# A change to a kernel

A Trainium2 kernel in raw Bass. Each change is traced through the code before it is run; then its result is given, and at the end why.

## The inputs

From the reference program:

~~~python
D_MODEL = 1024
BATCH = 1
SEQ = 256
DEPTH = 2
D_FF = 2816
FFN_HALF = 0.5
DN_HEAD_DIM = 128
DN_HEADS = D_MODEL // 128
DN_WIDTH = DN_HEADS * DN_HEAD_DIM
DN_CONV = 4
DN_CHUNK = 64
SB_HEAD_DIM = 128
SB_HEADS = D_MODEL // 128
SB_WIDTH = SB_HEADS * SB_HEAD_DIM
SB_BLOCK = 128
IN_SIZES = (3 * DN_WIDTH, DN_WIDTH, DN_HEADS, DN_HEADS, SB_WIDTH, SB_WIDTH, SB_WIDTH, D_MODEL, D_MODEL)
N_IN = 4 * DN_WIDTH + 2 * DN_HEADS + 3 * SB_WIDTH + 2 * D_MODEL
RMS_EPS = 1e-6
L2_EPS = 1e-6
HEAD_DIM = 64
MLA_HEADS = 6
MLA_NOPE = 64
MLA_ROPE = 32
MLA_V = 64
MLA_Q_RANK = 256
MLA_KV_RANK = 128
ROPE_THETA = 10000.0
MLA_Q_BLOCK = 128
MOBA_HEADS = 6
MOBA_BLOCK = 256
MOBA_TOPK = 3
MOBA_Q_CHUNK = 32
DIL_PATTERNS = ((128, 1), (512, 4), (2048, 16))
DIL_GROUP_HEADS = 4
DIL_HEADS = DIL_GROUP_HEADS * len(DIL_PATTERNS)
N_ALIBI = DIL_HEADS + MOBA_HEADS
N_BRANCHES = 3
NORM_EPS = 1e-6
NEG_INF = -1e30
MLA_IN = MLA_Q_RANK + MLA_KV_RANK + MLA_ROPE
MLA_OUT = MLA_HEADS * MLA_V
def setup_inputs(seed=0):
    out = dict(first_inputs(seed))
    for name, value in second_inputs(seed + 1).items():
        if name != "x":
            out[name + "_2"] = value
    return out
def setup_inputs(seed=0):
    import zlib
    import numpy as np
    out = dict(_drawn_inputs(seed))
    spreads = {}
    factors = {'ffn1_norm_2': 8.0,
     'mix_norm_2': 8.0,
     'q_norm_2': 8.0,
     'kv_norm_2': 8.0,
     'ffn2_norm_2': 8.0,
     'final_norm_2': 5.171}
    for name, (base, spread) in spreads.items():
        noise = np.random.default_rng([zlib.crc32(name.encode()), seed]).standard_normal(out[name].shape)
        drawn = base * np.exp(spread * noise) if base else spread * noise
        out[name] = jnp.asarray(drawn.astype(out[name].dtype))
    for name, factor in factors.items():
        out[name] = (out[name] * factor).astype(out[name].dtype)
    return out
~~~

## The kernel

This version passes the check below. Parts that the changes do not touch are left out, as marked.

~~~python
from contextlib import ExitStack
import numpy as np
import concourse.bass as bass
from concourse import mybir
F32 = mybir.dt.float32
F32R = mybir.dt.float32r
ACT = mybir.ActivationFunctionType
ALU = mybir.AluOpType
AX = mybir.AxisListType
ds = bass.ds
P = 128
D = 1024
KC = D // P
T = 256
NT = T // P
F = 2816
LAYERS = 2
UNITS = F // 256
ITEM = 2048
RING = 3
# ... lines 21 to 23 left out
HEADS = 8
def const_table():
# ... lines 26 to 56 left out
    at, where = 0, {}
    for name, value in parts.items():
        where[name] = (at, at + value.shape[1])
# ... lines 60 to 68 left out
V_DN_OUT, V_SBQ, V_SBK, V_CONV = 0, 1, 2, 3
ROWS1 = V_CONV + 4 * 24
V_QN, V_KVN = 0, 2
ROWS2 = 3
BY_ROWS = ((0, 0), (0, 1), (1, 0), (1, 1))
BY_HALVES = ((0, 0), (1, 0), (0, 1), (1, 1))
# ... lines 75 to 89 left out
START = RING
class Phase:
    def __init__(self, base, loads, items, before):
        self.base, self.loads, self.items, self.before = base, list(loads), items, before
    def freed(self, j):
        if not isinstance(j, int) or j >= RING:
            return self.base + (j - 2 + START)
        former = max(i for i in range(self.before) if i % RING == j)
        return self.base + (former + 1 - self.before + START)
    def loaded(self, j):
        s = j % RING
        return 16 * (self.loads[s] + sum(copies(self.items[i][0]) for i in range(s, j + 1, RING)))
# ... lines 102 to 104 left out
def plan(first, second):
    out = []
    base0, loads0 = 0, [0] * RING
    for lists in (first, second):
        base, loads, phases = 0, [0] * RING, []
        for k, items in enumerate(lists):
            phases.append(Phase(base, loads, items, len(lists[k - 1])))
            loads, base = phases[-1].after(), base + len(items)
# ... lines 113 to 116 left out
def in_layer(block_plan, k, layer):
    phases, n, loads, base0, loads0 = block_plan
    p = phases[k]
    return Phase(layer * n + (base0 + p.base), [layer * loads[s] + (loads0[s] + p.loads[s]) for s in range(RING)],
                 p.items, p.before)
def build(nc, a, consts_dram, out_dram):
    where = const_table()[1]
    ncol = max(b for _, b in where.values())
    with ExitStack() as ctx:
        top = [(nc.sbuf_base + 63) // 64 * 64]
        def put(name, shape, dt=F32, at=None):
            here = top[0] if at is None else at
            t = nc.alloc_sbuf_tensor_at(name, [P] + shape, dt, offset=here)
            size = 4 * int(np.prod(shape))
            if at is None:
                top[0] = (here + size + 63) // 64 * 64
            assert here + size <= nc.sbuf_usable_end, (name, here + size, nc.sbuf_usable_end)
            return t
        x = put("x_tm", [NT, D])
        consts_at = top[0]
        consts = put("consts", [ncol])
        vecs = [put(f"vecs{b}", [LAYERS, n]) for b, n in enumerate((ROWS1, ROWS2))]
        gain_at = top[0]
        gain = put("gain_rows", [D])
        squares = put("square_sum", [4])
        mean_square = put("mean_square_part", [NT])
# ... lines 143 to 149 stand in the diff
        raw = [put(f"raw{s}", [ITEM]) for s in range(RING)]
        w_hi = [put(f"w_hi{s}", [ITEM], F32R) for s in range(RING)]
        w_lo = [put(f"w_lo{s}", [ITEM], F32R) for s in range(RING)]
        xn_at = top[0]
        xn_hi = put("xn_hi", [KC, T], F32R)
        xn_lo = put("xn_lo", [KC, T], F32R)
# ... lines 156 to 160 left out
        xg = put("x_gained", [4, 512], at=shared + 12288)
        squared = put("x_squared", [NT, D], at=shared + 20480)
        vrows = put("vrows", [4, P], at=shared + 28672)
        C = {k: consts[:, lo:hi] for k, (lo, hi) in where.items()}
        ident, ones = C["ident"], C["ones"]
        bank = [ctx.enter_context(nc.psum_tensor(f"bank{b}", [P, 512], F32)) for b in range(8)]
        pair = [b[:, :].rearrange("p (c t) -> p c t", c=2) for b in bank]
# ... lines 168 to 173 stand in the diff
        s_gain = sem("gain_loaded")
        s_xg = sem("x_times_gain")
        s_xT = sem("x_transposed")
        s_vT = sem("vecs_transposed")
        s_vecs = sem("vecs_ready")
        loaded = [sem(f"slot{s}_loaded") for s in range(RING)]
        s_hi = sem("item_hi")
        s_lo = sem("item_lo")
        s_used = sem("item_used")
# ... lines 183 to 186 left out
        s_root = sem("root_ready")
        s_rstd = sem("rstd_ready")
        s_xhi = sem("normed_hi")
        s_xlo = sem("normed_lo")
        s_gact = sem("gate_activated")
        s_gu = sem("gate_up_first_tokens")
        s_hid = [sem(f"hidden_ready{t}") for t in range(NT)]
        s_hT = sem("hidden_transposed")
# ... lines 195 to 200 stand in the diff
        plans = plan(first, second)
        blocks = range(2)
        n_gains, n_rest = 4 + 2, 3
        def norm_index(block, layer, k):
            return LAYERS * 3 * block + 3 * layer + k
        def ffn_index(block, layer, k):
            return LAYERS * 2 * block + 2 * layer + k
        last_norm = norm_index(2, 0, 0)
        b4 = [b[:, :].rearrange("p (h n) -> p h n", h=4) for b in bank]
# ... lines 210 to 217 left out
        def cols(w, at, n=256):
            return rows(w)[:, :, at:at + n] if isinstance(at, int) else rows(w)[:, :, ds(at, n)]
        def slot_view(t, k, n):
            return t[:, 0:k * n].rearrange("p (k n) -> p k n", k=k)
        def bring(sp, slot, dst, src, free=None):
            sp.lower_val(src.offset * 4)
            if free is not None:
                sp.wait_ge(s_lo, free)
            sp.dma_start(dst, src).then_inc(loaded[slot], 16)
        def split_hi(act, p, j):
            slot, n = j % RING, width(p.items[j][0])
            act.wait_ge(loaded[slot], p.loaded(j))
            act.wait_ge(s_used, p.freed(j))
            act.activation(w_hi[slot][:, 0:n], raw[slot][:, 0:n], ACT.Copy).then_inc(s_hi, 1)
        def split_lo(dve, p, j):
            slot, n = j % RING, width(p.items[j][0])
            dve.wait_ge(s_hi, p.base + (j + 1))
            dve.tensor_tensor(w_lo[slot][:, 0:n], raw[slot][:, 0:n], w_hi[slot][:, 0:n].bitcast(F32),
                              ALU.subtract).then_inc(s_lo, 1)
# ... lines 237 to 240 left out
        def first_tokens(pe, p, q):
            for t in range(NT):
                for j in range(2):
                    n = 128 if p.items[j][0] == "mv2" else 256
                    if t == 0:
                        pe.wait_ge(s_lo, p.base + (j + 1 + START))
# ... lines 247 to 254 left out
                    if t == 1:
                        mm.then_inc(s_used, 1)
# ... lines 257 to 264 left out
        def by_tiles(pe, p, j, out, in_hi, in_lo, ready, count):
            slot = j % RING
            pe.wait_ge(s_lo, p.base + (j + 1 + START))
            hi, lo = slot_view(w_hi[slot], KC, 256), slot_view(w_lo[slot], KC, 256)
            for kc in range(KC):
                if kc % 2 == 0:
                    pe.wait_ge(ready, count + (kc // 2 + 1))
# ... lines 272 to 274 left out
            mm.then_inc(s_used, 1)
        def tokens(pe, slot, out, in_hi, in_lo, k=KC, n=256, off=0):
            hi = slot_view(w_hi[slot][:, off:off + k * n], k, n)
            lo = slot_view(w_lo[slot][:, off:off + k * n], k, n)
            for t in range(NT):
                for kc in range(k):
                    mm = product(pe, out[:, t, 0:n], in_hi[:, kc, P * t:P * t + P], in_lo[:, kc, P * t:P * t + P],
                                 hi[:, kc, :], lo[:, kc, :], kc == 0, kc == k - 1)
            return mm
        def half(n):
            return slice(512 * n, 512 * n + 512)
        def turned_x(order, c):
# ... lines 287 to 292 stand in the diff
            sp.dma_start(gain[:, :], row.partition_broadcast(P)).then_inc(s_gain, 16)
        def update_dve(dve, q, c, order, done, scale):
            t, n = order[c]
            if c < 3:
                dve.wait_ge(s_down, 3 * (q - 1) + (c + 1))
            else:
                dve.wait_ge(s_used, done)
            dve.scalar_tensor_tensor(out=x[:, t, half(n)], in0=bank[2 * t + n][:, :], scalar=scale,
# ... lines 301 to 308 stand in the diff
            if c == 0:
                dve.wait_ge(s_gain, 16 * q + 16)
            dve.tensor_tensor(xg[:, c, :], x[:, t, half(n)], gain[:, half(n)], ALU.mult).then_inc(s_xg, 1)
        def low_dve(dve, q, c, order):
            src, hi, lo = turned_x(order, c)
            dve.wait_ge(s_xhi, 4 * q + (c + 1))
            dve.tensor_tensor(lo, src, hi.bitcast(F32), ALU.subtract).then_inc(s_xlo, 1)
        def high_act(act, q, c, order):
            src, hi, _ = turned_x(order, c)
            act.wait_ge(s_xT, 4 * q + (c + 1))
            act.activation(hi, src, ACT.Copy).then_inc(s_xhi, 1)
        def square_act(act, q, t, updates):
            act.wait_ge(s_x, 4 * q + updates)
            act.activation(squared[:, t, :], x[:, t, :], ACT.Square, accum_out=squares[:, t:t + 1])
            act.drain()
        def root_act(act, t):
            act.activation(root[:, t], squares[:, t], ACT.Sqrt, bias=eps_col[:, 0:1],
                           scale=1.0 / D).then_inc(s_root, 1)
        def turn_pe(pe, q, c, order):
            pe.wait_ge(s_xg, 4 * q + (c + 1))
            t, n = order[c]
            for k in range(4):
                mm = pe.transpose(b4[2 * t + n][:, k, :], xg[:, c, P * k:P * k + P], ident)
            mm.then_inc(s_xT, 1)
        def mixers(q):
            return 4 * (q // 3)
        def roots(q):
            return 2 * (q // 3) * 2 + (0, 1, 3)[q % 3]
        def keep_warm(pe, b, n):
# ... lines 338 to 349 stand in the diff
            if not late:
                split_hi(act, p, 1)
            high_act(act, q, 0, BY_HALVES)
            if late:
                split_hi(act, p, 1)
            else:
                square_act(act, q, 0, 3)
            high_act(act, q, 1, BY_HALVES)
            if late:
                square_act(act, q, 0, 3)
            square_act(act, q, 1, 4)
            high_act(act, q, 2, BY_HALVES)
            high_act(act, q, 3, BY_HALVES)
            root_act(act, slice(0, NT))
            split_hi(act, p, 2)
        def to_ffn_dve(dve, q, p, update):
            late = q % 3 == 2
            if not late:
                split_lo(dve, p, 0)
            for c in range(4):
                update(dve, q, c, BY_HALVES)
                gain_dve(dve, q, c, BY_HALVES)
                if c == 1:
                    if late:
                        split_lo(dve, p, 0)
                    low_dve(dve, q, 0, BY_HALVES)
            low_dve(dve, q, 1, BY_HALVES)
            split_lo(dve, p, 1)
            low_dve(dve, q, 2, BY_HALVES)
            low_dve(dve, q, 3, BY_HALVES)
            dve.wait_ge(s_root, roots(q) + 1)
            dve.reciprocal(rstd[:, :], root[:, :]).then_inc(s_rstd, 1)
            split_lo(dve, p, 2)
# ... lines 383 to 390 stand in the diff
            act.activation(squared[:, t, half(n)], x[:, t, half(n)], ACT.Square,
                           accum_out=squares[:, c:c + 1]).then_inc(s_sq, 1)
            act.drain()
        def token_root_act(act, q, t):
            act.wait_ge(s_base, NT * (q // 3) + (t + 1))
            act.activation(root[:, t:t + 1], squares[:, 2 * t + 1:2 * t + 2], ACT.Sqrt, bias=mean_square[:, t:t + 1],
                           scale=1.0 / D).then_inc(s_root, 1)
        def to_mixer_act(act, q, p):
            split_hi(act, p, 0)
# ... lines 400 to 412 left out
        def mean_square_dve(dve, q, t):
            dve.wait_ge(s_sq, mixers(q) + (2 * t + 1))
            dve.tensor_scalar(mean_square[:, t:t + 1], squares[:, 2 * t:2 * t + 1], 1.0 / D, EPS, ALU.mult,
                              ALU.add).then_inc(s_base, 1)
        def scaled_gain_dve(dve, q, t):
            if t == 0:
                dve.wait_ge(s_gain, 16 * q + 16)
            dve.wait_ge(s_root, roots(q) + (t + 1))
            dve.reciprocal(rstd[:, t:t + 1], root[:, t:t + 1])
            dve.drain()
            for n in range(2):
                dve.scalar_tensor_tensor(out=xg[:, 2 * t + n, :], in0=x[:, t, half(n)], scalar=rstd[:, t:t + 1],
                                         in1=gain[:, half(n)], op0=ALU.mult, op1=ALU.mult).then_inc(s_xg, 1)
        def to_mixer_dve(dve, q, p, update):
# ... lines 427 to 430 left out
            update(dve, q, 2, BY_ROWS)
            scaled_gain_dve(dve, q, 0)
            update(dve, q, 3, BY_ROWS)
            low_dve(dve, q, 0, BY_ROWS)
            low_dve(dve, q, 1, BY_ROWS)
            split_lo(dve, p, 1)
            mean_square_dve(dve, q, 1)
            scaled_gain_dve(dve, q, 1)
# ... lines 439 to 445 stand in the diff
                k = slice(4 * h, 4 * h + 4)
                bring(sp, slot, dst[:, :, 0, :], cols(gate_w, u * 256 + gate_at)[:, k, :], p.freed(j))
# ... lines 448 to 454 stand in the diff
                gate_up(0, u, 1, u * 3)
                way_down(1, u - 1, u * 3 + 1)
            way_down(2, UNITS - 1, FFN_ITEMS - 1)
# ... lines 458 to 463 stand in the diff
                elif h == 0 and not (isinstance(u, int) and u == 1):
# ... lines 465 to 470 stand in the diff
                    mm.then_inc(s_used, 1)
# ... lines 472 to 478 stand in the diff
                        turn_pe(pe, q, 2, BY_HALVES)
                        turn_pe(pe, q, 3, BY_HALVES)
            def turn_hidden(u, par):
                for t in range(NT):
                    pe.wait_ge(s_hid[t], f * UNITS + (u + 1))
                for kk in range(2):
                    for t in range(NT):
                        mm = pe.transpose(bank[6 + par][:, 256 * kk + P * t:256 * kk + P * t + P],
# ... lines 487 to 497 left out
            def unit(u, par, start=False):
# ... lines 499 to 503 left out
                pe.wait_ge(s_lo, p.base + (u * 3 + (2 + START)))
                down_half(0, 1, 1 - par, start)
                turn_hidden(u, par)
                down_half(1, 1, 1 - par).then_inc(s_used, 1)
            def finish(pe, c, order):
                if c == 0:
                    pe.wait_ge(s_hlo, f * UNITS + UNITS)
                    pe.wait_ge(s_lo, p.base + (FFN_ITEMS + START))
# ... lines 512 to 514 left out
                mm.then_inc(s_down if c < 3 else s_used, 1)
# ... lines 516 to 523 left out
        def ffn_act(act, p, q, f):
            act.wait_ge(s_rstd, 1 + 2 * (q // 3) + (q % 3) // 2)
            def gates(u):
                for t in range(NT):
                    if t == 0:
                        act.wait_ge(s_gu, f * UNITS + (u + 1))
                    else:
                        act.wait_ge(s_used, p.base + ((1 if isinstance(u, int) and u == 0 else u * 3) + (1 + START)))
                    act.activation(gate_act[:, t, :], bank[gate_bank(u) + t][:, 0:256], ACT.Silu,
                                   scale=rstd[:, t:t + 1]).then_inc(s_gact, 1)
            def hi_hidden(u, par):
                act.wait_ge(s_hT, f * UNITS + (u + 1))
                act.activation(hid_hi[par][:, :, :], pair[6 + par], ACT.Copy).then_inc(s_hhi, 1)
            def next_hi(j, slot, n_loaded):
                act.wait_ge(loaded[slot], n_loaded)
                act.wait_ge(s_used, p.freed(j))
                act.activation(w_hi[slot][:, :], raw[slot][:, :], ACT.Copy).then_inc(s_hi, 1)
# ... lines 541 to 561 left out
        def ffn_dve(dve, p, q, f):
# ... lines 563 to 593 left out
            def update(dve, q, c, order):
                update_dve(dve, q, c, order, p.base + (FFN_ITEMS + START), 0.5)
            return update
        def out_pe(pe, p, j0, ready, count, sizes):
            first = [sum(sizes[:i]) for i in range(len(sizes))]
# ... lines 599 to 644 left out
        early = shared + 73728
# ... lines 646 to 664 left out
        small = {}
# ... lines 666 to 686 left out
        s_sm_d = sem("gates_dve")
# ... lines 688 to 753 left out
        def wait_read(engine, l, j):
            signal, per_layer, count = read_by(j)
            engine.wait_ge(signal, l * per_layer + count)
        def bring_phase(sp, p, parts, before=None):
# ... lines 758 to 1037 left out
        def mixer1_act(act, pm, po, q, l):
# ... lines 1039 to 1048 left out
            for j, (kind, arg) in enumerate(pm.items):
# ... lines 1050 to 1068 left out
                act.wait_ge(s_used, pm.base + (j + 1 + START))
                b = pair[j % 2]
                if kind in "kqv":
# ... lines 1072 to 1074 left out
                    for c in range(2):
                        ins = act.activation(conv_acc[i % 2][:, c, :], b[:, c, :], ACT.Copy,
                                             scale=conv_weight(l, i, 0, c))
                    ins.then_inc(s_tap, 1)
                elif kind == "ba":
                    act.activation(ba_rows[0:16, :], b[0:16, 0, :], ACT.Copy).then_inc(s_read, 1)
                elif kind in ("sbq", "sbk"):
# ... lines 1082 to 1086 left out
                    act.activation(sb_root[:, :], sb_ss[:, :], ACT.Sqrt, bias=eps_col[:, 1:2]).then_inc(s_sbroot, 1)
                elif kind == "sbv":
                    i = SBV.index(j)
                    act.activation(sv[:, :, 256 * i:256 * i + 256], b, ACT.Copy).then_inc(s_read, 1)
                elif kind == "gb":
                    i = j - GB0
                    act.activation(gate_b[:, 2 * i:2 * i + 2, :], b, ACT.Copy).then_inc(s_read, 1)
# ... lines 1094 to 1111 left out
                if j == LEVEL0 + 9:
                    act.wait_ge(s_oss, l + 1)
                    act.activation(small["sso"][:, :, :], small["rso"][:, :, :], ACT.Sqrt).then_inc(s_oroot, 1)
            out1_act(act, po, l)
        def kq_squares_act(act, l, n):
            act.wait_ge(s_kqt, l * 8 + (n + 1))
            if n:
                act.wait_ge(s_kss, l * 8 + n)
            act.activation(kq_sq[:, :, :], b4[KQ_BANK[n % 2]], ACT.Square).then_inc(s_ksq, 1)
# ... lines 1121 to 1127 stand in the diff
            act.activation(small["absu"][:, :, :], small["softp"][:, :, :], ACT.Ln, bias=eps_col[:, 2:3])
            act.wait_ge(s_kss, l * 8 + 4)
            act.activation(small["ninv"][:, :, :], small["ssk"][:, :, :], ACT.Ln,
                           bias=eps_col[:, 0:1]).then_inc(s_sm_a, 1)
        def delta_decays_act(act, l):
            act.wait_ge(s_sm_d, l * 3 + 3)
            act.activation(small["egc"][:, :, :], small["gcum"][:, :, :], ACT.Exp)
            act.activation(small["kend"][:, :, :], small["kend"][:, :, :], ACT.Exp).then_inc(s_sm_a, 1)
        def decays_act(act, l, p):
# ... lines 1137 to 1139 left out
            act.activation(De[p % 2][:, :, :], De[p % 2][:, :, :], ACT.Exp).then_inc(s_De, 1)
        def row_decays_act(act, l, G):
# ... lines 1142 to 1144 left out
            act.activation(egb[:, :, :], b4[2], ACT.Exp).then_inc(s_egb, 1)
        def stick_logs_act(act, l, r):
# ... lines 1147 to 1155 left out
            act.activation(both[:, :, :], both[:, :, :], ACT.Ln, bias=eps_col[:, 2:3]).then_inc(s_ln, 1)
        def stick_weights_act(act, l, r):
            for i in range(2):
                act.wait_ge(s_R, l * 8 + (2 * r + i + 1))
                act.activation(sticks[r % 2][:, i, :], stick_bank(r, i)[:, 0:384], ACT.Exp).then_inc(s_w, 1)
        def stick_out_act(act, l, r):
            for i in range(2):
                h = 2 * r + i
                act.wait_ge(s_pv, l * 8 + (h + 1))
                act.activation(ob_hi[:, h, :], stick_bank(r, i)[:, 0:256], ACT.Copy).then_inc(s_obhi, 1)
        def delta_act(act, l, step):
# ... lines 1167 to 1172 left out
            if step == 0:
                wait_pe(L5A)
                out = small_blocks(2, 32)
                for b in (32, 96):
                    dst = coupled[b:b + 32].rearrange("p h (c n) -> p c h n", c=NT)[:, :, :, 0:32]
# ... lines 1178 to 1208 left out
        def mixer1_dve(dve, pm, po, q, l):
            dve.wait_ge(s_rest, 16 * n_rest)
            for j, (kind, arg) in enumerate(pm.items):
# ... lines 1212 to 1240 left out
                if kind == "b":
# ... lines 1242 to 1244 left out
                    dve.wait_ge(s_used, pm.base + (j + 1 + START))
                    dve.tensor_tensor(gate_b[:, 2 * i:2 * i + 2, :], pair[j % 2], gate_b[:, 2 * i:2 * i + 2, :],
                                      ALU.mult).then_inc(s_readv, 1)
# ... lines 1248 to 1271 left out
        def kq_sums_dve(dve, l, n):
            dst = small[("ssk", "ssq")[n // 4]][:, :, 2 * (n % 4):2 * (n % 4) + 2]
            dve.wait_ge(s_ksq, l * 8 + (n + 1))
            dve.tensor_reduce(dst, kq_sq[:, :, :].rearrange("p (c h) n -> p c h n", c=NT), AX.X,
                              ALU.add).then_inc(s_kss, 1)
        def delta_gates_dve(dve, l, j):
            ba = bank[6][:, 64:96].rearrange("p (c h) -> p c h", c=2)
            if j == 6:
# ... lines 1280 to 1286 stand in the diff
                                         in1=small["absu"][:, :, :], op0=ALU.max, op1=ALU.add)
                dve.drain()
                dve.scalar_tensor_tensor(out=small["graw"][:, :, :], in0=small["softp"][:, :, HEADS:2 * HEADS],
                                         scalar=-1.0, in1=small["alog_e"][:, 0:1, :].to_broadcast([P, 2, HEADS]),
                                         op0=ALU.mult, op1=ALU.mult).then_inc(s_sm_d, 1)
                dve.tensor_tensor(small["lnss"][:, :, :], small["ninv"][:, :, :], small["softp"][:, :, 0:HEADS],
                                  ALU.add)
            if j == 10:
# ... lines 1295 to 1299 left out
                dve.tensor_tensor(small["kend"][:, :, :], bank[6][:, 16:32].rearrange("p (c h) -> p c h", c=2),
                                  small["key"][:, :, :], ALU.subtract).then_inc(s_sm_d, 1)
# ... lines 1302 to 1328 left out
        def sb_sums_dve(dve, l, n):
            dve.wait_ge(s_sbsq, l * 8 + (n + 1))
            dve.tensor_reduce(sb_ss[:, :], sb_sq[:, :, :], AX.X, ALU.add).then_inc(s_sbss, 1)
        def sb_scale_dve(dve, l, j, n):
# ... lines 1333 to 1337 left out
            dve.tensor_tensor(sb_tok[n % 2][:, :, :].rearrange("p t (h n) -> p (t h) n", h=2), b4[j % 2],
                              bc(sb_rn[:, :], P), ALU.mult).then_inc(s_readv, 1)
        def sb_ready_dve(dve, l, n):
            r, is_k = n // 2, n % 2
            dst = (sq_, sk_)[is_k][:, 2 * r:2 * r + 2, :]
            col = (V_SBQ, V_SBK)[is_k]
            dve.wait_ge(s_sbt, l * 8 + (n + 1))
            dve.tensor_scalar(dst, pair[5], vecs[0][:, l, col:col + 1], float(P) ** 0.5 if is_k else 1.0, ALU.mult,
                              ALU.mult).then_inc(s_sbr, 1)
        def stick_softplus_dve(dve, l, r):
# ... lines 1348 to 1353 left out
            for i in range(2):
                w = sticks[r % 2][:, i, :].rearrange("p (a n) -> p a n", a=3)[:, 0:3:2, :]
                dve.tensor_tensor(w, w, over(C["sb_mask"][:, 0:P], 2), ALU.mult).then_inc(s_sp, 1)
# ... lines 1357 to 1422 left out
        def out1_dve(dve, pm, po, l):
# ... lines 1424 to 1440 left out
            def update(dve, q, c, order):
                update_dve(dve, q, c, order, po.base + (len(OUT1) + START), 1.0)
# ... lines 1443 to 1643 left out
        def mixer2_pe(pe, pm, po, q, l):
            first_tokens(pe, pm, q)
            for j, (kind, _) in enumerate(MIX2):
# ... lines 1647 to 1653 left out
                if j >= RING:
                    done = sum(1 for i in range(j - 2) if i != UP)
# ... lines 1656 to 1724 left out
        def mixer2_act(act, pm, po, q, l):
            for j, (kind, _) in enumerate(MIX2):
# ... lines 1727 to 1729 left out
                if kind == "up":
                    for i in range(8):
# ... lines 1732 to 1735 left out
                        if i < 6:
                            dst, src = (qm, km)[i // 3], pair[(3, 4, 5, 6, 7, 3)[i]]
# ... lines 1738 to 1773 left out
                if j == CKV + 2:
                    act.wait_ge(s_lss, l + 1)
                    act.activation(lroot[:, 0, :], bank[5][:, 0:T], ACT.Sqrt, bias=eps_col[:, 3:4], scale=96.0 / 256)
                    act.activation(lroot[:, 1, :], bank[5][:, T:2 * T], ACT.Sqrt, bias=eps_col[:, 0:1],
                                   scale=1.0 / P).then_inc(s_lroot, 1)
# ... lines 1779 to 1784 left out
        def mixer2_dve(dve, pm, po, q, l):
            for j, (kind, _) in enumerate(MIX2):
# ... lines 1787 to 1821 left out
                if j == CKV + 4:
                    dve.wait_ge(s_lhi, l + 1)
                    dve.tensor_tensor(c_lo[:, :, :], latent[:, :, :], c_hi[:, :, :].bitcast(F32),
                                      ALU.subtract).then_inc(s_llo, 1)
            return out2_dve(dve, po, l)
        def out2_pe(pe, po, l):
            outs = ((o_mla, 0, 3), (o_mob, 3, 3), (o_dil, 6, 2))
            pe.wait_ge(s2_read, l * (N2 - 1) + (N2 - 1))
            for j in range(4):
                pe.wait_ge(s_lo, po.base + (j + 1 + START))
# ... lines 1832 to 1837 left out
                mm.then_inc(s_used, 1)
# ... lines 1839 to 1844 left out
        def out2_act(act, po, l):
# ... lines 1846 to 1849 left out
            for j in range(6):
                split_hi(act, po, j + 3)
                if j < 4:
                    s = slice(2 * j, 2 * j + 2)
                    act.wait_ge(s2_mg, l * 4 + (j + 1))
                    act.activation(xn_hi[:, s, :], merged2[:, s, :], ACT.Copy).then_inc(s2_mhi, 1)
        def out2_dve(dve, po, l):
            split_lo(dve, po, 1)
            split_lo(dve, po, 2)
            for j in range(4):
                s = slice(2 * j, 2 * j + 2)
                dve.wait_ge(s2_gate, l * 4 + (j + 1))
                dve.wait_ge(s_used, po.base + (j + 1 + START))
# ... lines 1863 to 1869 left out
                dve.tensor_tensor(merged2[:, s, :], p[0][:, :, :], p[2][:, :, :], ALU.add).then_inc(s2_mg, 1)
                dve.wait_ge(s2_mhi, l * 4 + (j + 1))
                dve.tensor_tensor(xn_lo[:, s, :], merged2[:, s, :], xn_hi[:, s, :].bitcast(F32),
                                  ALU.subtract).then_inc(s2_mlo, 1)
# ... lines 1874 to 1876 left out
            def update(dve, q, c, order):
                update_dve(dve, q, c, order, po.base + (len(OUT2) + START), 1.0)
# ... lines 1879 to 1884 left out
        W = a
        ffn_weights = {
            (0, 0): lambda l: (W["ffn1_w_in"][l], 0, W["ffn1_w_in"][l], F, W["ffn1_w_out"][l]),
            (0, 1): lambda l: (W["ffn2_w_in"][l], 0, W["ffn2_w_in"][l], F, W["ffn2_w_out"][l]),
            (1, 0): lambda l: (W["ffn1_w_gate_2"][l], 0, W["ffn1_w_up_2"][l], 0, W["ffn1_w_down_2"][l]),
            (1, 1): lambda l: (W["ffn2_w_gate_2"][l], 0, W["ffn2_w_up_2"][l], 0, W["ffn2_w_down_2"][l]),
        }
        gain_of = {
            (0, 0): "ffn1_norm", (0, 1): "ffn2_norm", (1, 0): "ffn1_norm_2", (1, 1): "ffn2_norm_2",
        }
# ... lines 1895 to 1923 stand in the diff
                for k in range(2):
                    q = norm_index(b, l, 2 * k)
                    to_ffn_pe(pe, q, finish)
                    finish = ffn_pe(pe, in_layer(plans[b], 3 * k, l), q, ffn_index(b, l, k))
                    if k == 0:
                        to_mixer_pe(pe, q + 1, finish)
                        finish = mixer_pe[b](pe, in_layer(plans[b], 1, l), in_layer(plans[b], 2, l), q + 1, l)
            for c in range(4):
# ... lines 1932 to 1963 stand in the diff
                ins = dve.memset(eps_col[:, i:i + 1], v)
            ins.then_inc(s_setup, 1)
# ... lines 1966 to 1999 stand in the diff
            for l in range(LAYERS):
                mixer1_pool(pool, l)
def kernel(**inputs):
    import concourse.bacc as bacc
    from concourse.bass_utils import run_bass_kernel_spmd
# ... lines 2005 to 2012 left out
~~~

## The check

Each version is built for the chip and then run in the instruction-level simulator with its race detector on. The run must end, and the outputs must be finite and agree with the reference within bounds. A version can fail by a data race, a semaphore race, a deadlock, NaN or inf, wrong values, a read of memory that it has not written, or a refusal by the build. The simulator fills memory that was never written with NaN and refuses most reads of bytes that still belong to an earlier tile. The race detector takes semaphore waits and drains, with what follows from them, as order. Queue order serves between TensorE's matmuls and transposes, except in the row-tile case below; on another engine it does not order a compute instruction's write after an earlier compute instruction's read, whatever the distance. It also counts as data races, when nothing orders them, two engines on one PSUM bank and 32-partition quadrant, reads included; two matmuls from different row tiles of one tiling mode into one bank and quadrant; and two Pool instructions in which different Q7 cores both read or both write the same 16 partitions, the cores being counted from each operand's start partition. A wait on an engine's compute instruction covers its earlier compute instructions. Most reads of SBUF or PSUM bytes last written under another tensor's name are refused, padding included.

## Change 1, to the kernel above

~~~diff
--- before.py
+++ after.py
@@ -143,7 +143,7 @@
         root = put("root", [NT])
         rstd = put("rstd", [NT])
         eps_col = put("eps_col", [4])
-        dta = put("dt_alog", [LAYERS, 2, HEADS])
+        dta = put("dt_alog", [2, LAYERS, HEADS])
         spare = put("spare", [START + 4])
         warm = put("warm", [1])
         zeros = put("zeros", [P], F32R)
@@ -168,6 +168,9 @@
         def sem(name):
             return ctx.enter_context(nc.semaphore(name))
         s_const = sem("x_loaded")
+        s_first = sem("first_rows_loaded")
+        s_first_hi = sem("first_rows_hi")
+        s_first_lo = sem("first_rows_lo")
         s_gains = sem("gains_loaded")
         s_rest = sem("rest_loaded")
         s_setup = sem("setup_done")
@@ -195,6 +198,7 @@
         s_hhi = sem("hidden_hi")
         s_hlo = sem("hidden_lo")
         s_y = sem("out_ready")
+        s_yact = sem("out_ready_act")
         s_stored = sem("stored")
         first = [FFN_LIST, MIX1, OUT1, FFN_LIST]
         second = [FFN_LIST, MIX2, OUT2, FFN_LIST]
@@ -287,6 +291,9 @@
             t, n = order[c]
             s = slice(4 * n, 4 * n + 4)
             return b4[2 * t + n], xn_hi[:, s, tok(t)], xn_lo[:, s, tok(t)]
+        def bring_x(sp, n):
+            sp.dma_start(x[:, :, half(n)], a["x"].rearrange("b (t p) d -> p (b t) d", p=P)[:, :, half(n)]
+                         ).then_inc(s_const, 16)
         def bring_gain(sp, p, row):
             sp.lower_val(row.offset * 4)
             sp.wait_ge(s_lo, p.freed(0))
@@ -301,8 +308,8 @@
                                      in1=x[:, t, half(n)], op0=ALU.mult, op1=ALU.add).then_inc(s_x, 1)
             dve.drain()
         def first_x_dve(dve, q, c, order, done, scale):
-            if c == 0:
-                dve.wait_ge(s_const, 32)
+            if c % 2 == 0:
+                dve.wait_ge(s_const, 32 + 8 * c)
             dve.memset(spare[:, START + c:START + c + 1], 0.0).then_inc(s_x, 1)
         def gain_dve(dve, q, c, order):
             t, n = order[c]
@@ -338,12 +345,50 @@
             for i in range(n):
                 pe.matmul(bank[b][:, 0:P], zeros[:, :], zeros[:, :], start=(i == 0), stop=(i == n - 1))
         def to_ffn_pe(pe, q, finish):
-            pe.wait_ge(s_const, 32)
+            pe.wait_ge(s_const, 16)
             for c in range(3):
                 finish(pe, c, BY_HALVES)
             turn_pe(pe, q, 0, BY_HALVES)
             finish(pe, 3, BY_HALVES)
             turn_pe(pe, q, 1, BY_HALVES)
+        def first_rows(t, h):
+            return t[0][:, 1024 * h:1024 * h + 1024]
+        def first_ffn_act(act, p):
+            high_act(act, 0, 0, BY_HALVES)
+            act.wait_ge(s_first, 32)
+            act.wait_ge(s_used, p.freed(0))
+            act.activation(first_rows(w_hi, 0), first_rows(raw, 0), ACT.Copy).then_inc(s_first_hi, 1)
+            high_act(act, 0, 1, BY_HALVES)
+            act.wait_ge(loaded[0], p.loaded(0))
+            act.activation(first_rows(w_hi, 1), first_rows(raw, 1), ACT.Copy).then_inc(s_hi, 1)
+            square_act(act, 0, 0, 3)
+            square_act(act, 0, 1, 4)
+            split_hi(act, p, 1)
+            high_act(act, 0, 2, BY_HALVES)
+            high_act(act, 0, 3, BY_HALVES)
+            root_act(act, slice(0, NT))
+            split_hi(act, p, 2)
+        def first_ffn_dve(dve, p, update):
+            def low(h, ready, count, done):
+                dve.wait_ge(ready, count)
+                dve.tensor_tensor(first_rows(w_lo, h), first_rows(raw, h), first_rows(w_hi, h).bitcast(F32),
+                                  ALU.subtract).then_inc(done, 1)
+            for c in range(2):
+                update(dve, 0, c, BY_HALVES)
+                gain_dve(dve, 0, c, BY_HALVES)
+            low_dve(dve, 0, 0, BY_HALVES)
+            low(0, s_first_hi, 1, s_first_lo)
+            low(1, s_hi, p.base + 1, s_lo)
+            for c in range(2, 4):
+                update(dve, 0, c, BY_HALVES)
+                gain_dve(dve, 0, c, BY_HALVES)
+            low_dve(dve, 0, 1, BY_HALVES)
+            split_lo(dve, p, 1)
+            low_dve(dve, 0, 2, BY_HALVES)
+            low_dve(dve, 0, 3, BY_HALVES)
+            dve.wait_ge(s_root, roots(0) + 1)
+            dve.reciprocal(rstd[:, :], root[:, :]).then_inc(s_rstd, 1)
+            split_lo(dve, p, 2)
         def to_ffn_act(act, q, p):
             late = q % 3 == 2
             split_hi(act, p, 0)
@@ -383,8 +428,22 @@
         def to_mixer_pe(pe, q, finish):
             for c in range(4):
                 finish(pe, c, BY_ROWS)
+            if q == 1:
+                turn_vecs_pe(pe)
             turn_pe(pe, q, 0, BY_ROWS)
             turn_pe(pe, q, 1, BY_ROWS)
+        def turn_vecs_pe(pe):
+            pe.wait_ge(s_gains, 16 * n_gains)
+            for b in range(4):
+                n = ROWS1 if b < 2 else ROWS2
+                mm = pe.transpose(bank[7][:, P * b:P * b + n], vrows[0:n, b, :], ident[0:n, 0:n])
+            mm.then_inc(s_vT, 1)
+        def vecs_dve(dve):
+            dve.wait_ge(s_vT, 1)
+            for b in range(4):
+                n = ROWS1 if b < 2 else ROWS2
+                ins = dve.tensor_copy(vecs[b // 2][:, b % 2, 0:n], bank[7][:, P * b:P * b + n])
+            ins.then_inc(s_vecs, 1)
         def chunk_square_act(act, q, c):
             t, n = BY_ROWS[c]
             act.wait_ge(s_x, 4 * q + (c + 1))
@@ -439,7 +498,9 @@
             low_dve(dve, q, 2, BY_ROWS)
             low_dve(dve, q, 3, BY_ROWS)
             split_lo(dve, p, 2)
-        def ffn_sp(sp, p, gain_row, gate_w, gate_at, up_w, up_at, down_w):
+            if q == 1:
+                vecs_dve(dve)
+        def ffn_sp(sp, p, f, gain_row, gate_w, gate_at, up_w, up_at, down_w):
             bring_gain(sp, p, gain_row)
             def gate_up(slot, u, h, j):
                 dst = raw[slot][:, :].rearrange("p (k s n) -> p k s n", k=4, s=2)
@@ -448,7 +509,14 @@
                 bring(sp, slot, dst[:, :, 1, :], cols(up_w, u * 256 + up_at)[:, k, :])
             def way_down(slot, u, j):
                 bring(sp, slot, slot_view(raw[slot], 2, D), rows(down_w)[:, ds(u * 2, 2), :], p.freed(j))
-            gate_up(0, 0, 0, 0)
+            if f == 0:
+                dst = raw[0][:, :].rearrange("p (k s n) -> p k s n", k=4, s=2)
+                for k, signal in ((slice(0, 2), s_first), (slice(2, 4), loaded[0])):
+                    sp.dma_start(dst[:, k, 0, :], cols(gate_w, gate_at)[:, k, :]).then_inc(signal, 16)
+                    sp.dma_start(dst[:, k, 1, :], cols(up_w, up_at)[:, k, :]).then_inc(signal, 16)
+                bring_x(sp, 1)
+            else:
+                gate_up(0, 0, 0, 0)
             gate_up(1, 0, 1, 1)
             with sp.Fori(1, UNITS, 1) as u:
                 gate_up(2, u, 0, u * 3 - 1)
@@ -458,6 +526,7 @@
         def gate_bank(u):
             return 6 if isinstance(u, int) and u == 0 else 4
         def ffn_pe(pe, p, q, f):
+            early = f == 0
             def gate_up(u, h, t, j, slot, first):
                 if first:
                     pe.wait_ge(s_xlo, 4 * q + (2 * h + t + 1))
@@ -465,6 +534,8 @@
                     pe.wait_ge(s_hid[t], f * UNITS + u)
                 hi, lo = slot_view(w_hi[slot], 4, 512), slot_view(w_lo[slot], 4, 512)
                 for k in range(4):
+                    if early and first and h == 0 and t == 0 and k == 2:
+                        pe.wait_ge(s_lo, p.base + (j + 1 + START))
                     mm = product(pe, bank[(6 if first else 4) + t][:, :], xn_hi[:, 4 * h + k, tok(t)], xn_lo[:, 4 * h + k, tok(t)],
                                  hi[:, k, :], lo[:, k, :], h == 0 and k == 0, h == 1 and k == 3)
                 if t == 1:
@@ -472,7 +543,10 @@
                 elif h == 1:
                     mm.then_inc(s_gu, 1)
             def both(u, h, j, slot, first=False):
-                pe.wait_ge(s_lo, p.base + (j + 1 + START))
+                if early and first and h == 0:
+                    pe.wait_ge(s_first_lo, 1)
+                else:
+                    pe.wait_ge(s_lo, p.base + (j + 1 + START))
                 for t in range(NT):
                     gate_up(u, h, t, j, slot, first)
                     if first and h == 0 and t == 0:
@@ -1121,7 +1195,7 @@
         def delta_gates_act(act, l):
             act.wait_ge(s_sm_d, l * 3 + 1)
             act.activation(small["absu"][:, :, :], small["u"][:, :, :], ACT.Abs)
-            act.activation(small["alog_e"][:, 0:1, :], dta[:, l:l + 1, 1, :], ACT.Exp)
+            act.activation(small["alog_e"][:, 0:1, :], dta[:, 1, l:l + 1, :], ACT.Exp)
             act.drain()
             act.activation(small["softp"][:, :, :], small["absu"][:, :, :], ACT.Exp, scale=-1.0)
             act.drain()
@@ -1280,7 +1354,7 @@
                 dve.wait_ge(s_bat, l + 1)
                 dve.tensor_scalar(small["u"][:, :, 0:HEADS], ba[:, :, 0:HEADS], -1.0, None, ALU.mult)
                 dve.tensor_tensor(small["u"][:, :, HEADS:2 * HEADS], ba[:, :, HEADS:2 * HEADS],
-                                  dta[:, l:l + 1, 0, :].to_broadcast([P, 2, HEADS]), ALU.add).then_inc(s_sm_d, 1)
+                                  dta[:, 0, l:l + 1, :].to_broadcast([P, 2, HEADS]), ALU.add).then_inc(s_sm_d, 1)
             if j == 8:
                 dve.wait_ge(s_sm_a, l * 2 + 1)
                 dve.scalar_tensor_tensor(out=small["softp"][:, :, :], in0=small["u"][:, :, :], scalar=0.0,
@@ -1895,29 +1969,44 @@
         vec_rows = {0: [("dn_out_norm", 1), ("sb_q_norm", 1), ("sb_k_norm", 1)], 1: [("q_norm_2", 2), ("kv_norm_2", 1)]}
         layers = [(b, l) for b in blocks for l in range(LAYERS)]
         block = ctx.enter_context(nc.Block())
+        def store_y(engine, c):
+            t, n = BY_ROWS[c]
+            engine.dma_start(out_dram.rearrange("b (t p) d -> p (b t) d", p=P)[:, t, half(n)],
+                             xg[:, c, :]).then_inc(s_stored, 16)
+        def bring_small(sp):
+            for b in (0, 1):
+                at = 0
+                for name, n in vec_rows[b]:
+                    sp.dma_start(vrows[at:at + n, 2 * b:2 * b + 2, :],
+                                 W[name].rearrange("l (k p) -> k l p", p=P)).then_inc(s_gains, 16)
+                    at += n
+                if b == 0:
+                    sp.dma_start(vrows[at:at + 96, 0:2, :],
+                                 W["dn_conv_w"].rearrange("l j (k p) -> (j k) l p", p=P)).then_inc(s_gains, 16)
+            rest = slice(P, where["causal"][0])
+            sp.dma_start(consts[:, rest], consts_dram[:, rest]).then_inc(s_rest, 16)
+            for i, name in enumerate(("dn_dt_bias", "dn_a_log")):
+                sp.dma_start(dta[:, i, :, :], W[name].partition_broadcast(P)).then_inc(s_rest, 16)
         @block.sync
         def _(sp):
-            sp.dma_start(consts[:, 0:2 * P], consts_dram[:, 0:2 * P]).then_inc(s_const, 16)
-            sp.dma_start(x[:, :, :], W["x"].rearrange("b (t p) d -> p (b t) d", p=P)).then_inc(s_const, 16)
+            sp.dma_start(consts[:, 0:P], consts_dram[:, 0:P]).then_inc(s_const, 16)
+            bring_x(sp, 0)
             for b, l in layers:
-                ffn_sp(sp, in_layer(plans[b], 0, l), W[gain_of[b, 0]][l], *ffn_weights[b, 0](l))
+                ffn_sp(sp, in_layer(plans[b], 0, l), ffn_index(b, l, 0), W[gain_of[b, 0]][l], *ffn_weights[b, 0](l))
+                if (b, l) == (0, 0):
+                    bring_small(sp)
                 mixer_sp[b](sp, in_layer(plans[b], 1, l), in_layer(plans[b], 2, l), l)
-                ffn_sp(sp, in_layer(plans[b], 3, l), W[gain_of[b, 1]][l], *ffn_weights[b, 1](l))
+                ffn_sp(sp, in_layer(plans[b], 3, l), ffn_index(b, l, 1), W[gain_of[b, 1]][l], *ffn_weights[b, 1](l))
             sp.dma_start(gain[:, :], W["final_norm_2"].partition_broadcast(P)).then_inc(s_gain, 16)
-            for c, (t, n) in enumerate(BY_ROWS):
-                sp.wait_ge(s_y, c + 1)
-                sp.dma_start(out_dram.rearrange("b (t p) d -> p (b t) d", p=P)[:, t, half(n)],
-                             xg[:, c, :]).then_inc(s_stored, 16)
+            for c, signal, count in ((0, s_yact, 1), (1, s_y, 1), (3, s_y, 2)):
+                sp.wait_ge(signal, count)
+                store_y(sp, c)
             sp.wait_ge(s_stored, 16 * 4)
         @block.tensor
         def _(pe):
             pe.wait_ge(s_setup, 2)
-            pe.wait_ge(s_const, 32)
-            pe.wait_ge(s_gains, 16 * n_gains)
-            for b in range(4):
-                n = ROWS1 if b < 2 else ROWS2
-                pe.transpose(bank[7][:, P * b:P * b + n], vrows[0:n, b, :],
-                             ident[0:n, 0:n]).then_inc(s_used if b < START else s_vT, 1)
+            for i in range(START):
+                pe.matmul(bank[7][:, 0:P], zeros[:, :], zeros[:, :], start=True, stop=True).then_inc(s_used, 1)
             def finish(pe, c, order):
                 return None
             for b, l in layers:
@@ -1932,32 +2021,35 @@
                 finish(pe, c, BY_ROWS)
         @block.scalar
         def _(act):
-            for b in (0, 1):
-                at = 0
-                for name, n in vec_rows[b]:
-                    act.dma_start(vrows[at:at + n, 2 * b:2 * b + 2, :],
-                                  W[name].rearrange("l (k p) -> k l p", p=P)).then_inc(s_gains, 16)
-                    at += n
-                if b == 0:
-                    act.dma_start(vrows[at:at + 96, 0:2, :],
-                                  W["dn_conv_w"].rearrange("l j (k p) -> (j k) l p", p=P)).then_inc(s_gains, 16)
-            for i, name in enumerate(("dn_dt_bias", "dn_a_log")):
-                act.dma_start(dta[:, :, i, :], W[name].partition_broadcast(P)).then_inc(s_rest, 16)
-            rest = slice(2 * P, where["causal"][0])
-            act.dma_start(consts[:, rest], consts_dram[:, rest]).then_inc(s_rest, 16)
             act.wait_ge(s_setup, 1)
+            act.activation(warm[:, :], eps_col[:, 0:1], ACT.Copy)
             for b, l in layers:
                 for k in range(2):
                     q, p = norm_index(b, l, 2 * k), in_layer(plans[b], 3 * k, l)
-                    to_ffn_act(act, q, p)
+                    if q == 0:
+                        first_ffn_act(act, p)
+                    else:
+                        to_ffn_act(act, q, p)
                     ffn_act(act, p, q, ffn_index(b, l, k))
                     if k == 0:
                         pm = in_layer(plans[b], 1, l)
                         to_mixer_act(act, q + 1, pm)
                         mixer_act[b](act, pm, in_layer(plans[b], 2, l), q + 1, l)
-            for t in range(NT):
-                square_act(act, last_norm, t, 2 * t + 2)
-                root_act(act, slice(t, t + 1))
+            def scaled_act(t):
+                act.wait_ge(s_xg, 4 * last_norm + (2 * t + 1))
+                act.wait_ge(s_rstd, LAYERS * 2 * 2 + t + 1)
+                act.activation(xg[:, 2 * t, :], xg[:, 2 * t, :], ACT.Copy, scale=rstd[:, t:t + 1]).then_inc(s_yact, 1)
+            act.activation(warm[:, :], eps_col[:, 0:1], ACT.Sqrt)
+            chunk_square_act(act, last_norm, 0)
+            chunk_square_act(act, last_norm, 1)
+            token_root_act(act, last_norm, 0)
+            chunk_square_act(act, last_norm, 2)
+            scaled_act(0)
+            chunk_square_act(act, last_norm, 3)
+            token_root_act(act, last_norm, 1)
+            scaled_act(1)
+            act.wait_ge(s_yact, 2)
+            store_y(act, 2)
         @block.vector
         def _(dve):
             for i, v in enumerate((EPS, P * EPS, 1.0, 96 * EPS)):
@@ -1966,34 +2058,38 @@
             dve.memset(zeros[:, :].bitcast(F32), 0.0).then_inc(s_setup, 1)
             for i in range(START):
                 dve.memset(spare[:, i:i + 1], 0.0).then_inc(s_lo, 1)
-            dve.wait_ge(s_vT, 1)
-            for b in range(4):
-                n = ROWS1 if b < 2 else ROWS2
-                ins = dve.tensor_copy(vecs[b // 2][:, b % 2, 0:n], bank[7][:, P * b:P * b + n])
-            ins.then_inc(s_vecs, 1)
             def update(dve, q, c, order):
                 first_x_dve(dve, q, c, order, None, None)
             for b, l in layers:
                 for k in range(2):
                     q, p = norm_index(b, l, 2 * k), in_layer(plans[b], 3 * k, l)
-                    to_ffn_dve(dve, q, p, update)
+                    if q == 0:
+                        first_ffn_dve(dve, p, update)
+                    else:
+                        to_ffn_dve(dve, q, p, update)
                     update = ffn_dve(dve, p, q, ffn_index(b, l, k))
                     if k == 0:
                         pm = in_layer(plans[b], 1, l)
                         to_mixer_dve(dve, q + 1, pm, update)
                         update = mixer_dve[b](dve, pm, in_layer(plans[b], 2, l), q + 1, l)
-            q = last_norm
-            dve.wait_ge(s_gain, 16 * q + 16)
-            for t in range(NT):
-                update(dve, q, 2 * t, BY_ROWS)
-                update(dve, q, 2 * t + 1, BY_ROWS)
-            for t in range(NT):
-                dve.wait_ge(s_root, roots(q) + (t + 1))
-                dve.reciprocal(rstd[:, t:t + 1], root[:, t:t + 1])
+            def scaled_dve(t):
+                dve.wait_ge(s_root, roots(last_norm) + (t + 1))
+                dve.reciprocal(rstd[:, t:t + 1], root[:, t:t + 1]).then_inc(s_rstd, 1)
                 dve.drain()
-                for n in range(2):
-                    dve.scalar_tensor_tensor(out=xg[:, 2 * t + n, :], in0=x[:, t, half(n)], scalar=rstd[:, t:t + 1],
-                                             in1=gain[:, half(n)], op0=ALU.mult, op1=ALU.mult).then_inc(s_y, 1)
+                dve.tensor_scalar(xg[:, 2 * t + 1, :], xg[:, 2 * t + 1, :], rstd[:, t:t + 1], None,
+                                  ALU.mult).then_inc(s_y, 1)
+            def updated(c):
+                update(dve, last_norm, c, BY_ROWS)
+                gain_dve(dve, last_norm, c, BY_ROWS)
+            updated(0)
+            updated(1)
+            mean_square_dve(dve, last_norm, 0)
+            updated(2)
+            scaled_dve(0)
+            update(dve, last_norm, 3, BY_ROWS)
+            mean_square_dve(dve, last_norm, 1)
+            gain_dve(dve, last_norm, 3, BY_ROWS)
+            scaled_dve(1)
         @block.gpsimd
         def _(pool):
             pool.wait_ge(s_rest, 16 * n_rest)
~~~

### Trace

1. The hunks in order.
- `dta` becomes `[2, LAYERS, HEADS]`; its two readers change index.
- New semaphores: `s_first`, `s_first_hi`, `s_first_lo`, `s_yact`.
- `bring_x(sp, n)` loads one column half of `x` and adds 16 to `s_const`; `first_x_dve` waits `32 + 8 * c` at c = 0 and 2.
- `to_ffn_pe` waits `s_const` 16 instead of 32.
- `first_ffn_act` and `first_ffn_dve` split item 0 in slot 0 into two 1024-column parts.
- The vecs transposes and copies (bank 7) move to q = 1.
- `ffn_sp` takes `f`; for f = 0 it issues four part loads and `bring_x(sp, 1)`.
- `ffn_pe` waits on `s_first_lo`, then on `s_lo` at k = 2.
- `bring_small` moves the small loads to sync after the first FFN; the early constants shrink to columns 0:P.
- PE start: three zero matmuls into bank 7 raise `s_used`.
- The final norm is shared by ACT and DVE, with stores on SP and ACT.

2. `dta`. The writes are `dta[:, i, :, :]` with i = 0 the bias and 1 the log. The readers take `dta[:, 0, l:l + 1, :]` and `dta[:, 1, l:l + 1, :]`, still [P, 1, 8]. Size is unchanged, and the index agrees with the writer.

3. Counts of the small loads. Block 0 gives three vectors plus the convolution, block 1 two: six, as `n_gains = 4 + 2`. `s_rest` gets the constants and two `dta` loads: three, as `n_rest`. Both are waited for only in full. SP reaches `bring_small` after the last `way_down`, whose `s_lo` wait needs only FFN work, while PE needs `s_gains` only after `finish`. No cycle appears.

4. Ring arithmetic for item 0. With 33 items before, `freed(0)` is 0 + 30 + 1 - 33 + 3 = 1, `freed(1)` = 2, `freed(2)` = 3. The three PE matmuls give `s_used` = 3 and the three `spare` memsets `s_lo` = 3. The zero matmuls read `zeros` after `s_setup` 2. All start waits are met.

5. The halves of item 0. View `(k s n)` has 512 columns per k, so k 0:2 is columns 0:1024, the same as `first_rows(raw, 0)`. `s_first` gets two loads, waited at 32. `loaded[0]` gets the other two; a gate/up item had two `bring` copies before, so the total is kept. ACT raises `s_first_hi` to 1 and then `s_hi` to 1. DVE raises `s_first_lo` to 1 and `s_lo` to 4. PE waits `s_first_lo` 1, then at k = 2 `p.base + (j + 1 + START)` = 4. The rows k = 0, 1 are ready before their use, and t = 1 follows.

6. Could this opening deadlock? PE turns chunks 0 and 1 after `s_xg` 1 and 2. ACT makes `s_xhi` 1, first half, `s_xhi` 2, second half. DVE makes `s_xlo` 1, both low parts, then gains 2 and 3, then `low_dve` 1. PE runs h = 0, t = 0 on `s_xlo` 1, turns 2 and 3 on `s_xg` 3 and 4, then wants `s_xlo` 2. ACT's squares want `s_x` 3 and 4, which DVE gives after `s_hi` 1. Then `split_hi` 1 meets `split_lo` 1, `s_xhi` 3 and 4 follow, and the root reaches 1. The chain closes.

7. `s_const`. SP issues `consts[:, 0:P]` (+16), `bring_x(sp, 0)` (+16), then `bring_gain`, whose only wait is `s_lo` >= 1, met by the first `spare` memset. The four part loads follow with no wait, then `bring_x(sp, 1)` (+16) on `s_const`. Does anything hold the third load until the first two have landed? `s_lo` 1 comes from a memset that waits for nothing. So three loads are in flight on one semaphore.

8. The waits on it are PE `s_const` 16, DVE 32 and DVE 48. Only 48 needs all three. A value of 16 can come from the constants, from x half 0, or from parts of several. A value of 32 can come from half 1 with either other load. The Trainium skill's DMA page states that completion is not FIFO per issuing engine and that two in-flight DMAs sharing one semaphore can satisfy an intermediate wait before the first has landed. The kernel above the change waited 32 with exactly two loads, so it was unambiguous.

9. Is another wait closing the accesses? Chunk 0's multiply reads `x[:, 0, half(0)]` after the 32 wait and the `s_gain` wait, which concerns another load. PE's `ident` read rests on `s_const` 16 and, through `s_xg`, on the same two waits. Whatever the `s_gain` wait adds for the accesses, it does not settle which loads meet the waits on `s_const`. This is the finding: different increments can meet the waits.

10. Vecs at q = 1. `finish` waits on `s_hlo` for all units, so bank 7's earlier readers are done. `turn_vecs_pe` raises `s_vT` once and DVE waits 1. The mixer's first write to bank 7 is left out; so are the placements that might overlap `vrows`, and the first readers of `ones`.

11. The tail, `last_norm` = 12. `roots(12)` = 16, `mixers(12)` = 16, the base count is 8, and earlier `s_rstd` is 8: these match four rounds. `scaled_act(0)` waits `s_xg` 49 and `s_rstd` 9; `scaled_dve(0)` writes `xg[:, 1, :]` after a drain. `scaled_act(1)` takes 51 and 10. The root bias is squares[2t]/D + EPS, plus squares[2t+1]/D. Stores 0, 1 and 3 wait on `s_yact` 1, `s_y` 1 and 2; ACT stores 2 after `s_yact` 2; the final wait of 64 counts all four. ACT's rewrite of `squares` follows DVE's `s_rstd`, which followed the earlier root. Nothing breaks here.

12. Weighing. Arithmetic, shapes and the new order inside item 0 hold. The one fault is `s_const`, met at the start: three unordered loads, with waits at 16 and 32. The ambiguous wait itself comes first. Doubt remains on whether the checker treats loads issued on one queue as landing in order. The forecast is a semaphore race.

Verdict before the run: it fails with a semaphore race (chance of passing: 36 in 100).

### Result

The version failed with a semaphore race.

~~~text
SemaphoreRace: PE (I-1071) waits for semaphore $100 x_loaded >= 16, which can be met by SP (I-177) (incremented it to 16) and also by SP (I-178) (incremented it to 32): on hardware the wait may pass after either.
~~~

## Trying a fix

Step 9 already found this fault. The PE wait for 16 on `x_loaded`, which is `s_const`, can be met by SP's I-177 or I-178. The DVE wait for 32 has the same slip, because half 1 counts too. Here, where nothing orders the loads, each wait must count every load then in flight on its semaphore.

~~~diff
--- before.py
+++ after.py
@@ -169,4 +169,5 @@
             return ctx.enter_context(nc.semaphore(name))
         s_const = sem("x_loaded")
+        s_second_half = sem("x_second_half_loaded")
         s_first = sem("first_rows_loaded")
         s_first_hi = sem("first_rows_hi")
@@ -294,5 +295,5 @@
         def bring_x(sp, n):
             sp.dma_start(x[:, :, half(n)], a["x"].rearrange("b (t p) d -> p (b t) d", p=P)[:, :, half(n)]
-                         ).then_inc(s_const, 16)
+                         ).then_inc((s_const, s_second_half)[n], 16)
         def bring_gain(sp, p, row):
             sp.lower_val(row.offset * 4)
@@ -310,5 +311,5 @@
         def first_x_dve(dve, q, c, order, done, scale):
             if c % 2 == 0:
-                dve.wait_ge(s_const, 32 + 8 * c)
+                dve.wait_ge((s_const, s_second_half)[c // 2], 32 - 8 * c)
             dve.memset(spare[:, START + c:START + c + 1], 0.0).then_inc(s_x, 1)
         def gain_dve(dve, q, c, order):
@@ -346,5 +347,5 @@
                 pe.matmul(bank[b][:, 0:P], zeros[:, :], zeros[:, :], start=(i == 0), stop=(i == n - 1))
         def to_ffn_pe(pe, q, finish):
-            pe.wait_ge(s_const, 16)
+            pe.wait_ge(s_const, 32)
             for c in range(3):
                 finish(pe, c, BY_HALVES)
~~~

`s_const` now counts only the constants and half 0, and both of its waits ask for 32. Half 1 has its own semaphore, awaited at 16 before chunk 2. Chunk 0 still starts without half 1, and PE needed half 0 for its first turn anyway. One semaphore is added. The remaining risk is a hidden second fault, likely in the late vector copies from bank 7, the placement of `vrows` or the later load of `ones`. Chance of passing: 77 in 100.

The patched version passed the check.

The run confirms that the patched version passes the check; it was not run on a chip. The patch cures the fault: both waits on `s_const` now ask for its full total of 32, and half 1 is counted apart. DVE's chunk 0 still waits for the constants, which its multiply does not read; a semaphore for the identity alone would drop that. The hidden faults that the forecast guessed at, partly on left-out lines, did not show.

## Why change 1 failed

The rule is that a wait on a semaphore fed by several loads in flight is safe only at the total those loads can give. An increment that a wait does not count is safe when it is ordered after the wait or after the counted increments, and here it was ordered after neither. The Trainium skill's DMA page gives the ground, named in step 8. Before the change, two loads gave 32 and the waits asked for 32.

On a chip too, by the DMA page, PE's wait for 16 could pass before `ident` has landed, or DVE's wait for 32 before the `x` half has; the reads themselves also follow the `s_gain` wait. No chip run is shown.

The trace in hindsight. The cause was reached: steps 7 and 8 decided it, and both hold. The counts of steps 3, 4 and 11 also hold when recounted. The result settles the doubt in step 12, since the checker does not take loads issued by SP as landing in order. Step 10 left the bank 7 handover to the mixer, the placements that might overlap `vrows` and the first readers of `ones` on left-out lines; the patched version keeps those lines, and the check shows no fault there.

To carry over. When a DMA load is split or added on a semaphore already used by other loads in flight, compare every wait with the total those loads can give: a wait below that total names no particular load, whatever the issue order, unless the loads that it does not count are ordered after the wait or after the counted increments.
